# Stick-breaking attention: key blocks 1 to 3 pre-summed for the first key block's remainder

A Trainium2 kernel in raw Bass, reviewed for correctness before it was run.

## The reference

~~~python
import jax, jax.numpy as jnp
from jax import lax
import numpy as np
D_MODEL = 1024
BATCH = 1
SEQ = 512
DEPTH = 2
ATT_HEAD_DIM = 64
ATT_DIM = D_MODEL // 2
ATT_HEADS = ATT_DIM // ATT_HEAD_DIM
Q_BLOCK = 128
CONV_DIM = D_MODEL // 2
CONV_WIDTH = 3
POOL_WINDOWS = (2, 4, 8, 16)
N_POOL_GROUPS = len(POOL_WINDOWS)
POOL_DIM = D_MODEL // 2
POOL_GROUP_DIM = POOL_DIM // N_POOL_GROUPS
N_BRANCHES = 3
BRANCH_DIM = D_MODEL // 2
IN_COLS = 3 * ATT_DIM + 3 * CONV_DIM + POOL_DIM + N_BRANCHES * D_MODEL
PEER_HEADS = 8
N_KEYS = 128
N_EXPERTS = N_KEYS * N_KEYS
PEER_QUERY_DIM = 256
PEER_HALF_DIM = PEER_QUERY_DIM // 2
PEER_TOPK = 16
PEER_TOKEN_CHUNK = 128
PLE_DIM = 256
RMS_EPS = 1e-6
kernel_name = "hybrid_stickbreak_conv_pool_peer"
def rmsnorm(x, g):
    xf = x.astype(jnp.float32)
    y = xf * lax.rsqrt(jnp.mean(xf * xf, axis=-1, keepdims=True) + RMS_EPS)
    return (y * g.astype(jnp.float32)).astype(x.dtype)
def stick_breaking_attention(q, k, v):
    b, h, s, dh = q.shape
    nb = s // Q_BLOCK
    scale = dh ** -0.5
    q_blocks = q.reshape(b, h, nb, Q_BLOCK, dh).transpose(2, 0, 1, 3, 4)
    k_pos = jnp.arange(s)
    def block(args):
        blk, q_blk = args
        q_pos = blk * Q_BLOCK + jnp.arange(Q_BLOCK)
        mask = k_pos[None, :] < q_pos[:, None]
        z = jnp.einsum('bhqd,bhkd->bhqk', q_blk, k).astype(jnp.float32) * scale
        log_beta = jax.nn.log_sigmoid(z)
        log_stay = jnp.where(mask, jax.nn.log_sigmoid(-z), 0.0)
        log_remain = lax.cumsum(log_stay, axis=3, reverse=True) - log_stay
        w = jnp.where(mask, jnp.exp(log_beta + log_remain), 0.0)
        return jnp.einsum('bhqk,bhkd->bhqd', w.astype(v.dtype), v)
    out = lax.map(block, (jnp.arange(nb), q_blocks))
    return out.transpose(1, 2, 0, 3, 4).reshape(b, h, s, dh)
def causal_short_conv(u, w):
    s = u.shape[1]
    up = jnp.pad(u, ((0, 0), (CONV_WIDTH - 1, 0), (0, 0)))
    return sum(w[j] * up[:, j:j + s] for j in range(CONV_WIDTH))
def causal_pool_mixer(u, pool_w):
    s = u.shape[1]
    pos = jnp.arange(s)
    outs = []
    for gi, win in enumerate(POOL_WINDOWS):
        ug = u[..., gi * POOL_GROUP_DIM:(gi + 1) * POOL_GROUP_DIM].astype(jnp.float32)
        cs = jnp.cumsum(ug, axis=1)
        shifted = jnp.pad(cs, ((0, 0), (win, 0), (0, 0)))[:, :s]
        count = jnp.minimum(pos + 1, win).astype(jnp.float32)
        pooled = (cs - shifted) / count[None, :, None] - ug
        outs.append(jnp.einsum('bsc,cd->bsd', pooled.astype(u.dtype), pool_w[gi]))
    return jnp.concatenate(outs, axis=-1)
def peer_ffn(xn, w_query, sub_keys, expert_u, expert_v):
    b, s, d = xn.shape
    q = jnp.einsum('bsd,dn->bsn', xn, w_query).reshape(b, s, PEER_HEADS, 2, PEER_HALF_DIM)
    scores = jnp.einsum('bshpc,hpkc->bshpk', q, sub_keys).astype(jnp.float32)
    half_vals, half_idx = lax.top_k(scores, PEER_TOPK)
    cand_vals = (half_vals[..., 0, :, None] + half_vals[..., 1, None, :]).reshape(
        b, s, PEER_HEADS, PEER_TOPK * PEER_TOPK)
    cand_idx = (half_idx[..., 0, :, None] * N_KEYS + half_idx[..., 1, None, :]).reshape(
        b, s, PEER_HEADS, PEER_TOPK * PEER_TOPK)
    top_vals, top_pos = lax.top_k(cand_vals, PEER_TOPK)
    expert_idx = jnp.take_along_axis(cand_idx, top_pos, axis=-1)
    gates = jax.nn.softmax(top_vals, axis=-1)
    n_chunks = (b * s) // PEER_TOKEN_CHUNK
    n_sel = PEER_HEADS * PEER_TOPK
    xc = xn.reshape(n_chunks, PEER_TOKEN_CHUNK, d)
    ic = expert_idx.reshape(n_chunks, PEER_TOKEN_CHUNK, n_sel)
    gc = gates.reshape(n_chunks, PEER_TOKEN_CHUNK, n_sel).astype(xn.dtype)
    def chunk(args):
        x_t, i_t, g_t = args
        u = jnp.take(expert_u, i_t, axis=0)
        act = jax.nn.gelu(jnp.einsum('ted,td->te', u, x_t)) * g_t
        return jnp.einsum('te,ted->td', act, jnp.take(expert_v, i_t, axis=0))
    return lax.map(chunk, (xc, ic, gc)).reshape(b, s, d)
def setup_inputs(seed: int = 0) -> dict:
    key = jax.random.key(seed)
    ks = jax.random.split(key, 20)
    def nrm(k, shape, scale):
        return jax.random.normal(k, shape, jnp.float32) * scale
    return {
        "x": nrm(ks[0], (BATCH, SEQ, D_MODEL), 1.0),
        "p": nrm(ks[1], (DEPTH, BATCH, SEQ, PLE_DIM), 1.0),
        "norm_mix": 1.0 + nrm(ks[2], (DEPTH, D_MODEL), 0.02),
        "w_in": nrm(ks[3], (DEPTH, D_MODEL, IN_COLS), D_MODEL ** -0.5),
        "q_norm": 1.0 + nrm(ks[4], (DEPTH, ATT_HEAD_DIM), 0.02),
        "k_norm": 1.0 + nrm(ks[5], (DEPTH, ATT_HEAD_DIM), 0.02),
        "conv_w": nrm(ks[6], (DEPTH, CONV_WIDTH, CONV_DIM), CONV_WIDTH ** -0.5),
        "pool_w": nrm(ks[7], (DEPTH, N_POOL_GROUPS, POOL_GROUP_DIM, POOL_GROUP_DIM), POOL_GROUP_DIM ** -0.5),
        "pool_scale": 1.0 + nrm(ks[8], (DEPTH, POOL_DIM), 0.02),
        "w_branch": nrm(ks[9], (DEPTH, N_BRANCHES, BRANCH_DIM, D_MODEL), BRANCH_DIM ** -0.5),
        "w_out": nrm(ks[10], (DEPTH, D_MODEL, D_MODEL), D_MODEL ** -0.5),
        "norm_ffn": 1.0 + nrm(ks[11], (DEPTH, D_MODEL), 0.02),
        "w_query": nrm(ks[12], (DEPTH, D_MODEL, PEER_HEADS * PEER_QUERY_DIM), D_MODEL ** -0.5),
        "sub_keys": nrm(ks[13], (DEPTH, PEER_HEADS, 2, N_KEYS, PEER_HALF_DIM), PEER_HALF_DIM ** -0.5),
        "expert_u": nrm(ks[14], (DEPTH, N_EXPERTS, D_MODEL), D_MODEL ** -0.5),
        "expert_v": nrm(ks[15], (DEPTH, N_EXPERTS, D_MODEL), PEER_HEADS ** -0.5),
        "norm_ple": 1.0 + nrm(ks[16], (DEPTH, D_MODEL), 0.02),
        "w_ple_gate": nrm(ks[17], (DEPTH, D_MODEL, D_MODEL), D_MODEL ** -0.5),
        "w_ple_proj": nrm(ks[18], (DEPTH, PLE_DIM, D_MODEL), PLE_DIM ** -0.5),
    }
def reference(x, p, norm_mix, w_in, q_norm, k_norm, conv_w, pool_w, pool_scale, w_branch,
              w_out, norm_ffn, w_query, sub_keys, expert_u, expert_v, norm_ple,
              w_ple_gate, w_ple_proj):
    b, s, _ = x.shape
    splits = np.cumsum([ATT_DIM, ATT_DIM, ATT_DIM, CONV_DIM, CONV_DIM, CONV_DIM, POOL_DIM])
    h = x
    for i in range(DEPTH):
        xn = rmsnorm(h, norm_mix[i])
        proj = jnp.einsum('bsd,dn->bsn', xn, w_in[i])
        q, k, v, cb, cc, cu, pu, gate_logits = jnp.split(proj, splits, axis=-1)
        def heads(t):
            return t.reshape(b, s, ATT_HEADS, ATT_HEAD_DIM).transpose(0, 2, 1, 3)
        qh = rmsnorm(heads(q), q_norm[i])
        kh = rmsnorm(heads(k), k_norm[i])
        att = stick_breaking_attention(qh, kh, heads(v))
        att = att.transpose(0, 2, 1, 3).reshape(b, s, ATT_DIM)
        conv = cb * causal_short_conv(cc * cu, conv_w[i])
        pool = causal_pool_mixer(pu, pool_w[i]) * pool_scale[i]
        branches = jnp.stack([att, conv, pool], axis=2)
        branch_d = jnp.einsum('bsjc,jcd->bsjd', branches, w_branch[i])
        gates = jax.nn.sigmoid(gate_logits.reshape(b, s, N_BRANCHES, D_MODEL))
        mixed = jnp.sum(gates * branch_d, axis=2)
        h = h + jnp.einsum('bsd,de->bse', mixed, w_out[i])
        h = h + peer_ffn(rmsnorm(h, norm_ffn[i]), w_query[i], sub_keys[i], expert_u[i], expert_v[i])
        ple_gate = jax.nn.sigmoid(jnp.einsum('bsd,de->bse', rmsnorm(h, norm_ple[i]), w_ple_gate[i]))
        h = h + ple_gate * jnp.einsum('bsr,rd->bsd', p[i], w_ple_proj[i])
    return h
_drawn_inputs = setup_inputs
def setup_inputs(seed=0):
    import zlib
    import numpy as np
    out = dict(_drawn_inputs(seed))
    spreads = {}
    factors = {'q_norm': 4.365, 'k_norm': 4.07, 'pool_scale': 2.696, 'norm_ple': 32.829}
    for name, (base, spread) in spreads.items():
        noise = np.random.default_rng([zlib.crc32(name.encode()), seed]).standard_normal(out[name].shape)
        drawn = base * np.exp(spread * noise) if base else spread * noise
        out[name] = __import__('jax').numpy.asarray(drawn.astype(out[name].dtype))
    for name, factor in factors.items():
        out[name] = (out[name] * factor).astype(out[name].dtype)
    return out
~~~

## The kernel before

This version passed the check below.

Parts that the change does not touch are left out, as marked.

~~~python
import concourse.bass as bass
from concourse import mybir
from contextlib import ExitStack, contextmanager
P = 128
D, SEQ, DEPTH = 1024, 512, 2
DC = D // P
DH, SCALE_ROOT = 64, 8.0
NBLK = SEQ // P
PAIRS = 4
GROUPS = 4
NB = 3
HP, NK, TOPK = 16, 128, 16
PH = HP // 2
SLOTS = PH * TOPK
EPS = 1e-6
RING, RAW, AHEAD = 8, 4, 4
EG = 4
NG = NK // EG
MT = 3
M = MT * P
N_MIX = 0
N_GATE = N_MIX + 8 * PAIRS
N_BR = N_GATE + NB * DC
N_OUT = N_BR + NB * DC // 2
N_QRY = N_OUT + DC
N_U = N_QRY + HP
N_V = N_U + NK
N_PT = N_V + NK
N_PLE = N_PT + 4
T = N_PLE + DC
assert T % RING == 0 and N_U % RING == 4 and N_V % RING == 4
EARLY = 15
LAST_E = 2 * (EARLY - 1)
X_ODD = N_U + EARLY * EG
X_END = X_ODD + 12 * (EARLY - 1)
assert X_END + 7 * EG == N_PT and NG == 2 * EARLY + 2
TURNS = ((12, 8), (12, 19), (9, 29))
HOT_E, POOL_E, LAST_T = 36, 124, 116
EXP_TAIL = 110
V_MIX = 0
V_BR = V_MIX + 8 * PAIRS
V_OUT = V_BR + NB * DC
V_QRY = V_OUT + DC
V_ADD = V_QRY + HP
V_ALL = V_ADD + DC
X_READ = (NB + 2) * (DC - 1)
A_U = NB * DC
EARLY_PJ = 4
A_PLE = A_U + NK
A_ALL = A_PLE + DC
assert V_ALL % 4 == 0
C_GAIN = 0
C_QG = C_GAIN + DEPTH * 3 * DC
C_KG = C_QG + DEPTH
C_CW = C_KG + DEPTH
C_PS = C_CW + DEPTH * GROUPS * 3
C_WIN = C_PS + DEPTH * GROUPS
C_CNT = C_WIN + GROUPS
C_EPS = C_CNT + GROUPS * 16
C_QEPS = C_EPS + 1
NVEC = C_QEPS + 1
TB = 32
NTB = M // TB
QUADS = M // 4
HOT_END = HOT_E + QUADS * 2 // 3
HOT_PARTS = ((HOT_E, (EARLY * EG - HOT_E) // 8), (EARLY * EG, (HOT_END - EARLY * EG) // 8))
assert TB // 4 == DC and HOT_END < EXP_TAIL < LAST_T and (POOL_E - AHEAD) % 8 == 0
def quads_at(e):
    k = (e - HOT_E) % 8
    first = (e - HOT_E) // 8 * 12 + k // 2 * 3 + k % 2 * 2
    return range(first, first + 2 - k % 2)
DVE_LAYER, DVE_PAIR, DVE_TURN = 205, 12, 2
LOWEST = -3.0e38
class Steps:
    def __init__(self, eng, sem, passed):
        self.eng, self.sem, self.base, self.k, self.passed = eng, sem, 0, 0, passed
    def link(self, ins, apart=False):
        self.k += 1
        ins.then_inc(self.sem, 1)
        self.eng.wait_ge(self.sem, self.base + self.k)
        if apart:
            self.eng.sem_inc(self.passed, 1)
    @contextmanager
    def loop(self, trips, per, start=0):
        base, k = self.base, self.k
        with self.eng.Fori(start, start + trips) as i:
            self.base, self.k = i * per + (base + k - start * per), 0
            yield i
            assert self.k == per, f"steps in this loop: {self.k}"
        self.base, self.k = base, k + trips * per
def trunk_kernel(nc, xT, stream, keys, vec, out):
    f32, f32r, u32 = mybir.dt.float32, mybir.dt.float32r, mybir.dt.uint32
    ALU, ACT, AX = mybir.AluOpType, mybir.ActivationFunctionType, mybir.AxisListType
    gate_table = nc.dram_tensor("gate_table", (NTB, P, NK * TB), f32, kind="Internal").ap()
    early = nc.dram_tensor("early", (P, NK, SEQ), f32, kind="Internal").ap()
# ... lines 96 to 103 left out
    KB = 1024
# ... lines 105 to 124 left out
    brh = sb("brh", o_x, [P, 2, GROUPS, SEQ], f32r)
    brl = sb("brl", o_x + 16 * KB, [P, 2, GROUPS, SEQ], f32r)
    sq = sb("sq", o_t + 39 * KB, [P, 2, SEQ])
    sqs = sb("sqs", o_t + 36 * KB, [P, SEQ])
    rs = [sb("rs_mix", o_t + 29 * KB // 2, [P, SEQ]), sb("rs_ffn", o_t + 36 * KB + 512, [P, SEQ]), sb("rs_ple", o_t + 8 * KB, [P, SEQ])]
    rs2 = sb("rs2", o_t + 12800, [P, SEQ])
    rsT = sb("rsT", o_c + 3776, [P, NBLK])
    xn = [sb(f"xn{c}", o, [P, SEQ]) for c, o in enumerate(
        [o_r + 24 * KB + 2 * KB * c for c in range(4)] + [o_t + 32 * KB, o_t + 34 * KB, o_t + 39 * KB, o_t + 41 * KB])]
    def packed(name, off, dt=f32):
        return [sb(f"{name}{s}", off + 4 * sum(SEQ - z * P for z in range(s)), [P, SEQ - s * P], dt) for s in range(NBLK)]
    attS = [packed(f"attS{h}_", o_r + 5 * KB * h) for h in range(2)]
    attSl = [packed(f"attSl{h}_", o_r + 5 * KB * h, f32r) for h in range(2)]
    attW = [packed(f"attW{h}_", o_r + 5 * KB * h) for h in range(2)]
    attSh = [packed(f"attSh{h}_", o_r + (10 + 5 * h) * KB, f32r) for h in range(2)]
    vT = sb("vT", o_t + 33 * KB // 2, [P, SEQ])
    qrs = sb("qrs", o_r + 20 * KB, [P, SEQ])
    ksq = sb("ksq", o_r + 22 * KB, [P, SEQ])
    qb = sb("qb", o_r + 24 * KB, [P, SEQ])
    kb = sb("kb", o_r + 26 * KB, [P, SEQ])
    vb = sb("vb", o_r + 28 * KB, [P, NBLK, P])
    ccb = sb("ccb", o_r + 30 * KB, [P, SEQ])
    uc = sb("uc", o_t, [P, 2 + SEQ])
    pw = sb("pw", o_t + 2112, [P, 5, 16 + SEQ])
    pfirst = sb("pfirst", o_t + 2112 + 10560, [P, 16])
    pv = sb("pv", o_r + 20 * KB, [P, SEQ])
    ph = sb("ph", o_r + 24 * KB, [P, SEQ], f32r)
    pl = sb("pl", o_r + 22 * KB, [P, SEQ], f32r)
    BR = sb("BR", o_b, [P, NB, GROUPS, SEQ])
    G3 = sb("G3", o_r, [P, NB, DC, SEQ])
    mh = sb("mh", o_r + 16 * KB, [P, DC, SEQ], f32r)
# ... lines 156 to 160 left out
    SC = sb("SC", o_t, [P, NBLK, HP, NK])
# ... lines 162 to 179 left out
    LB = sb("LB", o_r + 24 * KB, [P, 2, 4, 2, NK], f32r)
# ... lines 181 to 201 left out
    with ctx:
        banks = ctx.enter_context(nc.psum_tensor("banks", [P, 8, SEQ], f32))
# ... lines 204 to 208 left out
        def sem(name):
            return ctx.enter_context(nc.semaphore(name))
# ... lines 211 to 222 left out
        const_ready = sem("const_ready")
        passed = sem("passed")
        sq_ready, sq_used, root_ready = sem("sq_ready"), sem("sq_used"), sem("root_ready")
        xn_ready, xh_ready, xl_ready, x_read = sem("xn_ready"), sem("xh_ready"), sem("xl_ready"), sem("x_read")
        rs_ready, rs_turned = sem("rs_ready"), sem("rs_turned")
        gate_scaled, ple_scaled, pj_out = sem("gate_scaled"), sem("ple_scaled"), sem("pj_out")
        ple_added = sem("ple_added")
        scale_ready, square_ready = sem("scale_ready"), sem("square_ready")
        qk_sq, qk_ssq, qk_root, qk_ready = sem("qk_sq"), sem("qk_ssq"), sem("qk_root"), sem("qk_ready")
        v_turned, v_ready = sem("v_turned"), sem("v_ready")
        def two(name):
            return [sem(f"{name}{h}") for h in range(2)]
        z_ready, abs_ready, ln_ready, sp_ready = two("z_ready"), two("abs_ready"), two("ln_ready"), two("sp_ready")
        sp_masked, arg_ready, w_ready, w_masked = two("sp_masked"), two("arg_ready"), two("w_ready"), two("w_masked")
        sp_hi, sp_lo, signs_ready = two("sp_hi"), two("sp_lo"), sem("signs_ready")
        pv_ready, pv_taken = sem("pv_ready"), sem("pv_taken")
        pooled, pooled_hi, pooled_lo = sem("pooled"), sem("pooled_hi"), sem("pooled_lo")
        br_hi, br_lo, mix_ready, mix_hi, mix_lo = sem("br_hi"), sem("br_lo"), sem("mix_ready"), sem("mix_hi"), sem("mix_lo")
        sc_high = sem("sc_high")
        keys_hi, keys_lo, qh_ready, scores_out, sc_ready = sem("keys_hi"), sem("keys_lo"), sem("qh_ready"), sem("scores_out"), sem("sc_ready")
        top_ready, ex_ready, slots_ready, turned, tabs_ready = sem("top_ready"), sem("ex_ready"), sem("slots_ready"), sem("turned"), sem("tabs_ready")
        found_ready = sem("found_ready")
        hot_ready, hot_added, gates_low = sem("hot_ready"), sem("hot_added"), sem("gates_low")
        hot_used = sem("hot_used")
        staged = sem("staged")
        table_out = [sem("table_out0"), sem("table_out1")]
        gate_in = [sem("gate_in0"), sem("gate_in1")]
        early_in, early_out = [sem("early_in0"), sem("early_in1")], [sem("early_out0"), sem("early_out1")]
        a_ready, ah_ready, al_ready = sem("a_ready"), sem("ah_ready"), sem("al_ready")
        exp_ready, dve_step, pool_step = two("exp_ready"), sem("dve_step"), sem("pool_step")
        block = ctx.enter_context(nc.Block())
        def score_bank(k):
            return 6 if k == HP - 2 else 4 - k % 2 * 2
        def late_bank(m):
            return bank[(1, 0, 7, 3)[m - EARLY_PJ]]
# ... lines 258 to 291 left out
        def _(pool):
# ... lines 293 to 304 left out
            pool.affine_select(out=negtri[:, :], in_=negones[:, :], compare_op=ALU.is_ge, fill=0.0,
                               base=0, pattern=[[-1, P]], channel_multiplier=1).then_inc(const_ready, 1)
            def keep_later(buf, sb_, done):
                d = buf[sb_][:, 0:P]
                pool.affine_select(out=d, in_=d, compare_op=ALU.is_gt, fill=0.0,
                                   base=0, pattern=[[1, P]], channel_multiplier=-1).then_inc(done, 1)
            def gather_squares(o):
                pool.wait_ge(sq_ready, o * DC + 2)
                pool.tensor_tensor(sqs[:, :], sq[:, 0, :], sq[:, 1, :], ALU.add).then_inc(sq_used, 2)
                for c in range(2, DC - 1):
                    pool.wait_ge(sq_ready, o * DC + c + 1)
                    pool.wait_ge(sq_used, 2 + o * DC + c)
                    pool.tensor_tensor(sqs[:, :], sqs[:, :], sq[:, c % 2, :], ALU.add).then_inc(sq_used, 1)
            gather_squares(0)
            with pool.Fori(0, DEPTH) as l:
                with pool.Fori(0, PAIRS) as b:
                    a = l * (4 * PAIRS) + b * 4
                    for h in range(2):
                        for i, s in enumerate(reversed(range(NBLK))):
                            pool.wait_ge(sp_ready[h], a + i + 1)
                            apart(pool)
                            keep_later(attS[h], s, sp_masked[h])
                    for h in range(2):
                        for i, s in enumerate(reversed(range(NBLK))):
                            pool.wait_ge(w_ready[h], a + i + 1)
                            apart(pool)
                            keep_later(attW[h], s, w_masked[h])
                gather_squares(l * 3 + 1)
                def split(k, i=0):
                    n = l * T + i * 8 + k
                    pool.wait_ge(hi_split, n + 1)
                    pool.tensor_tensor(lo[k % RING][:, :], raw[k % RAW][:, :], hi[k % RING][:, :].bitcast(f32),
                                       ALU.subtract).then_inc(lo_split, 1)
                pool.wait_ge(lo_split, RAW + l * T + N_U + AHEAD)
                apart(pool)
                with pool.Fori(0, (POOL_E - AHEAD) // 8) as c:
                    for k in range(8):
# ... lines 342 to 367 left out
        def _(act):
# ... lines 369 to 375 left out
            def split(l, k, i=0):
# ... lines 377 to 379 left out
                act.wait_ge(tile_done, n + 1)
                act.activation(hi[k % RING][:, 0:w], raw[k % RAW][:, 0:w], ACT.Copy).then_inc(hi_split, 1)
            def square(l, k, c):
                if k == 0:
# ... lines 384 to 390 left out
            def round_h(l, k, c):
                gain = vt[:, bass.ds(l * (3 * DC) + C_GAIN + k * DC + c, 1)]
                act.activation(xh[:, c, :], hT[:, c, :], ACT.Copy, scale=gain).then_inc(xh_ready, 1)
            def root(l, k):
                act.wait_ge(sq_used, 2 + (l * 3 + k) * DC + DC)
# ... lines 396 to 409 left out
            act.wait_ge(const_ready, 1)
            act.activation(tri_r[:, :], negtri[:, :], ACT.Copy).then_inc(signs_ready, 1)
            act.activation(ones_r[:, :], negones[:, :], ACT.Copy).then_inc(signs_ready, 1)
            with act.Fori(0, DEPTH) as l:
                root(l, 0)
                act.wait_ge(scale_ready, l + 1)
                act.activation(rs2[:, :], rs[0][:, :], ACT.Square).then_inc(square_ready, 1)
                with act.Fori(0, PAIRS) as b:
# ... lines 418 to 431 left out
                    split(l, 6, b)
                    a = l * (4 * PAIRS) + b * 4
                    def decay(h):
                        for i, s in enumerate(in_turn):
                            act.wait_ge(abs_ready[h], a + i + 1)
                            act.activation(attS[h][s][:, :], attS[h][s][:, :], ACT.Exp, scale=-1.0)\
                               .then_inc(exp_ready[h], 1)
                    def logs(h):
                        for i, s in enumerate(reversed(range(NBLK))):
                            act.wait_ge(exp_ready[h], a + (1, 3, 3, 4)[i])
                            act.activation(attS[h][s][:, :], attS[h][s][:, :], ACT.Ln, bias=1.0)\
                               .then_inc(ln_ready[h], 1)
                    def high_sums(h):
                        for i, s in enumerate(reversed(range(NBLK))):
                            act.wait_ge(sp_masked[h], a + i + 1)
                            act.activation(attSh[h][s][:, :], attS[h][s][:, :], ACT.Copy).then_inc(sp_hi[h], 1)
                    def weights(h):
                        act.wait_ge(arg_ready[h], l * PAIRS + b + 1)
                        for s in reversed(range(NBLK)):
                            act.activation(attW[h][s][:, :], att[h][s], ACT.Exp).then_inc(w_ready[h], 1)
                    decay(0)
                    logs(0)
                    decay(1)
                    high_sums(0)
                    logs(1)
                    high_sums(1)
                    split(l, 7, b)
                    weights(0)
                    split(l, 8, b)
                    weights(1)
                    act.wait_ge(pooled, l * PAIRS + b + 1)
                    act.activation(ph[:, :], pv[:, :], ACT.Copy).then_inc(pooled_hi, 1)
                    split(l, 9, b)
                    split(l, 10, b)
# ... lines 466 to 479 left out
                for c in range(GROUPS):
                    act.wait_ge(x_read, l * X_READ + (NB - 1) * (DC - 1) + c + 1)
                    act.activation(brh[:, 0, c, :], BR[:, 0, c, :], ACT.Copy).then_inc(br_hi, 1)
                squash(NB - 1, DC - 1)
                split(l, N_GATE + DC - 1 + AHEAD, NB - 1)
                for j in range(NB):
# ... lines 486 to 489 left out
                    for c in range(GROUPS if j else 0):
                        act.activation(brh[:, j % 2, c, :], BR[:, j, c, :], ACT.Copy).then_inc(br_hi, 1)
                    if j > 0:
                        for k in range(DC // 2):
                            split(l, N_BR + (j - 1) * (DC // 2) + k + AHEAD)
                for m in range(DC):
                    if m % 2 == 0:
                        split(l, N_BR + DC + m // 2 + AHEAD)
                    act.wait_ge(mix_ready, l * DC + m + 1)
                    act.activation(mh[:, m, :], G3[:, 0, m, :], ACT.Copy).then_inc(mix_hi, 1)
                for m in range(DC):
                    split(l, N_OUT + m + AHEAD)
# ... lines 502 to 507 left out
                act.wait_ge(keys_in, l * 16 + 16)
                act.activation(keyhl[:, :, 0, :], keyraw[:, :, :], ACT.Copy).then_inc(keys_hi, 1)
                def take_scores(l, k):
                    act.wait_ge(scores_out, l * HP + k + 1)
# ... lines 512 to 515 left out
                def round_xn(c):
                    act.wait_ge(xn_ready, l * DC + c + 1)
                    if c < DC - 1:
                        act.wait_ge(x_read, l * X_READ + NB * (DC - 1) + c + 1)
                    act.activation(xh[:, c, :], xn[c][:, :], ACT.Copy).then_inc(xh_ready, 1)
                for k in range(HP):
                    if k == HP - 1:
                        for c in range(DC - 2):
                            round_xn(c)
                    act.wait_ge(tile_done, RING + l * T + N_QRY + k + 1)
                    act.activation(qh[:, k % 2, :], bank[k % 2][:, :], ACT.Copy).then_inc(qh_ready, 1)
                    if k == HP - 1:
                        round_xn(DC - 2)
# ... lines 529 to 550 left out
                def exponents(c):
                    act.wait_ge(top_ready, l * NBLK + c + 1)
                    act.activation(ex[:, :, :], ex[:, :, :], ACT.Exp, scale=rsT[:, c:c + 1]).then_inc(ex_ready, 1)
                for e in range(HOT_E):
# ... lines 555 to 584 left out
                def high(g, u):
                    act.wait_ge(a_ready, l * NG + g + 1)
                    act.activation(ah[:, u, :, :], af[:, :, :], ACT.Copy).then_inc(ah_ready, 1)
                for e in range(LAST_T, NK):
                    dense_gelu(N_U + e, e)
# ... lines 590 to 599 left out
                apart(act)
                def period(i, z, prep=True, ahead=True):
                    k0 = N_V + z * EG + AHEAD
                    split(l, k0, i)
# ... lines 604 to 618 left out
                for m in range(MT):
                    act.activation(vout[:, m, 0:SEQ], bank[m * 2][:, :], ACT.Copy).then_inc(vout_left, 1)
                def take_pj(m):
                    act.wait_ge(v_out, l * EARLY_PJ + m + 1)
                    act.activation(pj[:, m, :], bank[6 + m % 2][:, :], ACT.Copy).then_inc(pj_out, 1)
                def added(c):
                    act.wait_ge(dve_evac, 4 + l * V_ALL + V_ADD + c + 1)
# ... lines 626 to 669 left out
        def _(dve):
# ... lines 671 to 680 left out
            def split(l, k, i=0):
# ... lines 682 to 684 left out
                dve.tensor_tensor(lo[k % RING][:, 0:w], raw[k % RAW][:, 0:w],
                                  hi[k % RING][:, 0:w].bitcast(f32), ALU.subtract).then_inc(lo_split, 1)
            def inverse(l, k):
                dve.wait_ge(root_ready, l * 3 + k + 1)
                ins = dve.reciprocal(rs[k][:, :], rs[k][:, :])
                link(ins)
            def low_h(l, k, c, n):
                gain = vt[:, bass.ds(l * (3 * DC) + C_GAIN + k * DC + c, 1)]
                dve.wait_ge(xh_ready, n + c + 1)
                dve.scalar_tensor_tensor(xl[:, c, :], hT[:, c, :], gain, xh[:, c, :].bitcast(f32),
                                         ALU.mult, ALU.subtract).then_inc(xl_ready, 1)
            dve.wait_ge(vec_in, 16)
            dve.wait_ge(const_ready, 1)
# ... lines 698 to 705 left out
            with steps.loop(DEPTH, DVE_LAYER) as l:
# ... lines 707 to 710 left out
                with steps.loop(PAIRS, DVE_PAIR) as b:
# ... lines 712 to 719 left out
                    dve.tensor_tensor(kb[:, :], bank[1][:, :], rs[0][:, :], ALU.mult).then_inc(dve_evac, 1)
                    dve.wait_ge(qk_root, s1 * 2 + 1)
                    link(dve.reciprocal(qrs[:, :], qrs[:, :]))
                    dve.scalar_tensor_tensor(qb[:, :], qb[:, :], vt[:, bass.ds(l + C_QG, 1)], qrs[:, :],
                                             ALU.mult, ALU.mult).then_inc(qk_ready, 1)
                    dve.wait_ge(tile_done, n0 + 3)
                    dve.tensor_tensor(vT[:, :], bank[4][:, :], rs[0][:, :], ALU.mult).then_inc(dve_evac, 1)
                    dve.wait_ge(qk_root, s1 * 2 + 2)
                    link(dve.reciprocal(ksq[:, :], ksq[:, :]))
                    dve.scalar_tensor_tensor(kb[:, :], kb[:, :], vt[:, bass.ds(l + C_KG, 1)], ksq[:, :],
                                             ALU.mult, ALU.mult).then_inc(qk_ready, 1)
                    split(l, 5, b)
                    a = s1 * 4
                    def magnitudes(h):
                        for n, s in zip((2, 2, 3, 4), in_turn):
                            dve.wait_ge(z_ready[h], a + n)
                            dve.tensor_scalar(attS[h][s][:, :].bitcast(u32), att[h][s].bitcast(u32),
                                              0x7FFFFFFF, None, ALU.bitwise_and).then_inc(abs_ready[h], 1)
                    def softplus(h):
                        for i, s in enumerate(reversed(range(NBLK))):
                            dve.wait_ge(ln_ready[h], a + i + 1)
                            dve.scalar_tensor_tensor(attS[h][s][:, :], att[h][s], 0.0,
                                                     attS[h][s][:, :], ALU.max, ALU.add).then_inc(sp_ready[h], 1)
                    def low_sums(h):
                        for i, s in enumerate(reversed(range(NBLK))):
                            dve.wait_ge(sp_hi[h], a + i + 1)
                            dve.tensor_tensor(attSl[h][s][:, :], attS[h][s][:, :],
                                              attSh[h][s][:, :].bitcast(f32), ALU.subtract).then_inc(sp_lo[h], 1)
                    def pool_tokens():
                        taken(4)
                        for w in range(GROUPS):
                            link(dve.tensor_tensor(pw[:, w + 1, 16:], pw[:, w, 16:], pw[:, w, 16 - (1 << w):16 + SEQ - (1 << w)],
                                                   ALU.add))
                        total = pw[:, bass.ds(b + 1, 1), :].rearrange("p a t -> p (a t)")
                        link(dve.scalar_tensor_tensor(pv[:, :], total[:, 16:], vt[:, bass.ds(b + C_WIN, 1)], pw[:, 0, 16:],
                                                      ALU.mult, ALU.subtract))
                        link(dve.tensor_tensor(pfirst[:, :], total[:, 16:32], vt[:, bass.ds(b * 16 + C_CNT, 16)], ALU.mult))
                        dve.tensor_tensor(pv[:, 0:16], pfirst[:, :], pw[:, 0, 16:32], ALU.subtract).then_inc(pooled, 1)
                    magnitudes(0)
                    magnitudes(1)
                    dve.wait_ge(tile_done, n0 + 4)
                    dve.tensor_tensor(pw[:, 0, 16:], bank[0][:, :], rs[0][:, :], ALU.mult).then_inc(dve_evac, 1)
                    softplus(0)
                    low_sums(0)
                    split(l, 6, b)
                    dve.wait_ge(tile_done, n0 + 5)
                    dve.wait_ge(square_ready, l + 1)
                    dve.tensor_tensor(ccb[:, :], bank[1][:, :], rs2[:, :], ALU.mult).then_inc(dve_evac, 1)
                    softplus(1)
                    low_sums(1)
                    split(l, 7, b)
                    pool_tokens()
                    dve.wait_ge(v_turned, s1 + 1)
                    dve.tensor_copy(vb[:, :, :].rearrange("p s c -> p (s c)"), bank[2][:, :]).then_inc(v_ready, 1)
                    split(l, 8, b)
                    dve.wait_ge(pooled_hi, s1 + 1)
                    dve.tensor_tensor(pl[:, :], pv[:, :], ph[:, :].bitcast(f32), ALU.subtract).then_inc(pooled_lo, 1)
                    taken(5)
                    dve.wait_ge(tile_done, n0 + 6)
                    dve.tensor_tensor(uc[:, 2:2 + SEQ], bank[0][:, :], ccb[:, :], ALU.mult).then_inc(dve_evac, 1)
                    taken(6)
                    y = BR[:, 1, bass.ds(b, 1), :].rearrange("p a t -> p (a t)")
                    def tap(j):
                        return vt[:, bass.ds(l * (GROUPS * 3) + b * 3 + (C_CW + j), 1)]
                    link(dve.tensor_scalar(y, uc[:, 0:SEQ], tap(0), None, ALU.mult))
                    split(l, 9, b)
                    for j in range(1, 3):
                        link(dve.scalar_tensor_tensor(y, uc[:, j:j + SEQ], tap(j), y, ALU.mult, ALU.add))
                    link(dve.tensor_tensor(y, y, rs[0][:, :], ALU.mult))
                    dve.wait_ge(tile_done, n0 + 7)
                    dve.tensor_tensor(y, bank[1][:, :], y, ALU.mult).then_inc(dve_evac, 1)
                    dve.wait_ge(pv_ready, s1 + 1)
                    dve.tensor_copy(BR[:, 0, bass.ds(b, 1), :].rearrange("p a t -> p (a t)"), bank[2][:, :])\
                       .then_inc(pv_taken, 1)
# ... lines 794 to 811 left out
                def mixed_low(m):
                    dve.wait_ge(mix_hi, l * DC + m + 1)
                    dve.tensor_tensor(ml[:, m, :], G3[:, 0, m, :], mh[:, m, :].bitcast(f32), ALU.subtract).then_inc(mix_lo, 1)
                for m in range(DC - 1):
                    scale_gate(NB - 1, m)
# ... lines 817 to 821 left out
                for j in range(NB):
                    for m in range(DC):
# ... lines 824 to 835 left out
                        if j:
# ... lines 837 to 840 left out
                            else:
                                add.then_inc(mix_ready, 1)
                                if m:
                                    mixed_low(m - 1)
                mixed_low(DC - 1)
                for m in range(DC):
                    dve.wait_ge(tile_done, RING + l * T + N_OUT + m + 1)
                    dve.tensor_tensor(hT[:, m, :], hT[:, m, :], bank[m % 2][:, :], ALU.add).then_inc(dve_evac, 1)
                    if m < DC - 1:
                        split(l, N_OUT + m + AHEAD)
                    low_h(l, 1, m, l * (4 * DC) + DC)
                split(l, N_OUT + DC - 1 + AHEAD)
                dve.wait_ge(keys_hi, l + 1)
                dve.tensor_tensor(keyhl[:, :, 1, :], keyraw[:, :, :], keyhl[:, :, 0, :].bitcast(f32), ALU.subtract).then_inc(keys_lo, 1)
                def low_xn(c):
                    dve.wait_ge(xh_ready, l * (4 * DC) + 2 * DC + c + 1)
                    dve.tensor_tensor(xl[:, c, :], xn[c][:, :], xh[:, c, :].bitcast(f32), ALU.subtract).then_inc(xl_ready, 1)
                def take_scores(k):
                    dve.wait_ge(sc_high, l * HP + k + 1)
# ... lines 860 to 895 left out
                def select(c):
# ... lines 897 to 926 left out
                    for z, eq in ((0, eqi), (1, eqj)):
# ... lines 928 to 931 left out
                        link(dve.tensor_reduce(slot3[:, z, :, :], eq[:, :, :, :], AX.X, ALU.add))
                    dve.wait_ge(ex_ready, l * NBLK + c + 1)
                    link(dve.tensor_reduce(ssum[:, 0, :], ex[:, :, :], AX.X, ALU.add))
                    link(dve.reciprocal(ssum[:, 1, :], ssum[:, 0, :]))
# ... lines 936 to 947 left out
                def one_hots(n):
# ... lines 949 to 951 left out
                    dve.tensor_tensor(found[:, u, :, :, :], iota[:, :].unsqueeze(1).unsqueeze(1).to_broadcast(two),
                                      tabs[:, 0:2, cut].unsqueeze(3).to_broadcast(two), ALU.is_equal).then_inc(found_ready, 1)
                    if n >= 2:
                        add_low(n - 2)
# ... lines 956 to 960 left out
                def add_low(n):
                    t, q = n // DC, n % DC
                    dve.wait_ge(staged, l * QUADS + (n + 1))
                    cells = stage[t % 2][:, :, q * 4:q * 4 + 4]
                    dve.tensor_tensor(cells, cells, hot_pair[n % 2][:, 0], ALU.add).then_inc(hot_added, 1)
                for n in range(QUADS):
                    one_hots(n)
# ... lines 968 to 998 left out
                def begin(g, u, turn):
                    dve.wait_ge(al_ready, l * NG + g)
                    gated(g, u, turn)
                def period(i, z, prep=True, opens=False, taken=False):
                    k0 = N_V + z * EG + AHEAD
                    g = i * 2 + z + 1
# ... lines 1005 to 1018 left out
                    for r in range(4):
# ... lines 1020 to 1023 left out
                        dve.scalar_tensor_tensor(acc[:, :], vrow[r][:, :], aval[:, z, r:r + 1], acc[:, :],
                                                 ALU.mult, ALU.add).then_inc(axpy_done, 1)
                        if not opens and not taken:
                            split(l, k0 + r, i)
# ... lines 1028 to 1050 left out
                def add_values(c):
                    dve.wait_ge(turned_back, l * DC + c + 1)
                    dve.tensor_tensor(hT[:, c, :], hT[:, c, :], bank[2 * c % 6 + c // 3 % 2][:, :], ALU.add).then_inc(dve_evac, 1)
                def low_value(c):
                    low_h(l, 2, c, l * (4 * DC) + 3 * DC)
# ... lines 1056 to 1077 left out
                for m in range(DC):
# ... lines 1079 to 1087 left out
                    link(dve.tensor_tensor(pj[:, m, :], pj[:, m, :] if m < EARLY_PJ else late_bank(m)[:, :], ge[:, m % 2, :], ALU.mult))
                    dve.tensor_tensor(hT[:, m, :], hT[:, m, :], pj[:, m, :], ALU.add).then_inc(ple_added, 1)
                    if m < DC - 2:
                        split(l, N_PLE + m + AHEAD)
# ... lines 1092 to 1096 left out
        def _(pe):
# ... lines 1098 to 1101 left out
            def three(out_ap, w, mov_h, mov_l, first, last):
# ... lines 1103 to 1105 left out
                return ins
            def dense(l, k, out_ap, mov, i=0, after=None, half=None, late=None, signal=False):
                if half != 1:
                    pe.wait_ge(lo_split, RAW + l * T + i * 8 + k + 1)
# ... lines 1110 to 1119 left out
            def last_sums(o):
# ... lines 1121 to 1123 left out
                pe.matmul(bank[6][:, :], ones[:, :], sq[:, 1, :], start=False, stop=True,
                          skip_group_check=True).then_inc(sq_used, 1)
            with pe.Fori(0, DEPTH) as l:
                def pair(b, first):
                    s1 = l * PAIRS + b
                    v0 = l * V_ALL + b * 8
                    def taken(n):
                        pe.wait_ge(dve_evac, v0 + 4 + n)
                    def mix(k, to, half=None):
                        opening = first and k == 0
                        dense(l, k, bank[to][:, :], (xh, xl), b, (xl_ready, l * (4 * DC)) if opening else None, half,
                              late=l * 3 if opening else None)
                    def ssq(z):
                        pe.wait_ge(qk_sq, s1 * 2 + z + 1)
                        pe.matmul(bank[2 + z][:, :], headones[:, :], ksq[:, :], start=True, stop=True).then_inc(qk_ssq, 1)
                    def score(h, s, opens):
                        r = h * DH
                        pe.matmul(att[h][s], kb[r:r + DH, s * P:(s + 1) * P], qb[r:r + DH, s * P:SEQ],
                                  start=opens, stop=True, skip_group_check=True).then_inc(z_ready[h], 1)
                    def remain(h):
                        for i, s in enumerate(reversed(range(NBLK))):
                            pe.wait_ge(sp_lo[h], s1 * 4 + i + 1)
                            for j in range(s, NBLK):
                                for part in (attSh, attSl):
                                    ins = pe.matmul(att[h][s][:, (j - s) * P:], (tri_r if j == s else ones_r)[:, :],
                                                    part[h][j][:, :], start=False, stop=True, skip_group_check=True)
                        ins.then_inc(arg_ready[h], 1)
                    def weigh_both():
                        for h in range(2):
                            pe.wait_ge(w_masked[h], s1 * 4 + 4)
                        for s in range(NBLK):
                            for h in range(2):
                                r = h * DH
                                ins = pe.matmul(bank[2][r:r + DH, s * P:SEQ], vb[:, s, r:r + DH], attW[h][s][:, :],
                                                start=s == 0, stop=s == NBLK - 1, skip_group_check=True)
                        return ins
                    taken(-2)
                    mix(0, 0)
                    taken(0)
                    mix(1, 1)
                    pe.wait_ge(pv_taken, s1 + 1)
                    if not first:
                        ssq(0)
# ... lines 1167 to 1175 left out
                    taken(3)
                    pe.wait_ge(qk_ready, s1 * 2 + 2)
                    for s in in_turn:
                        for h in range(2):
# ... lines 1180 to 1184 left out
                    remain(1)
                    pe.wait_ge(w_ready[0], s1 * 4 + 4)
                    for s in range(NBLK):
                        ins = pe.transpose(bank[2][:, s * P:(s + 1) * P], vT[:, s * P:(s + 1) * P], ident[:, :])
                    ins.then_inc(v_turned, 1)
                    taken(5)
                    mix(6, 1)
                    pe.wait_ge(v_ready, s1 + 1)
                    weigh_both().then_inc(pv_ready, 1)
                    pe.wait_ge(pooled_lo, s1 + 1)
                    pe.wait_ge(lo_split, RAW + l * T + b * 8 + 8)
                    three(bank[3][:, :], (7, 0), ph[:, :], pl[:, :], True, True).then_inc(tile_done, 1)
                pair(0, True)
                with pe.Fori(1, PAIRS) as b:
# ... lines 1199 to 1203 left out
                for j in range(NB):
                    for m in range(DC):
# ... lines 1206 to 1209 left out
                        for c in range(GROUPS):
                            if m == 0:
                                pe.wait_ge(br_lo, (l * NB + j) * GROUPS + c + 1)
                            ins = three(bank[m % 2][:, :], (k % RING, (m % 2 * GROUPS + c) * P), brh[:, j % 2, c, :],
                                        brl[:, j % 2, c, :], c == 0, c == GROUPS - 1)
                        ins.then_inc(tile_done if m % 2 else half_out, 1)
                for m in range(DC):
                    pe.wait_ge(dve_evac, 4 + l * V_ALL + V_OUT + m - 1)
# ... lines 1218 to 1282 left out
                experts(LAST_T, NK - LAST_T)
                def values(i, z, first=False, last=False):
                    pe.wait_ge(al_ready, l * NG + i * 2 + z + 1)
                    for k in range(EG):
# ... lines 1287 to 1384 left out
def kernel(**inputs):
# ... lines 1386 to 1407 left out
    aps = [nc.dram_tensor(f"in_{k}", v.shape, mybir.dt.from_np(v.dtype), kind="ExternalInput").ap() for k, v in ins.items()]
    out = nc.dram_tensor("out_0", (P, DC, SEQ), mybir.dt.float32, kind="ExternalOutput").ap()
# ... lines 1410 to 1414 left out
~~~

## The change

For key block 0, the sum over later keys took three all-ones products, one per later block, each with a high and a low part. The change first adds the masked softplus tiles of blocks 1 to 3 into one `rest` tile per head. It splits that tile into float32r high and low parts and applies two matmuls over queries 128 to 511. This removes four matmuls per head and pair, at the cost of one masked copy, two adds and one split. The new tiles reuse the space of the query and key scratch buffers, which are idle at that point.

~~~diff
--- before.py
+++ after.py
@@ -68,9 +68,9 @@
 def quads_at(e):
     k = (e - HOT_E) % 8
     first = (e - HOT_E) // 8 * 12 + k // 2 * 3 + k % 2 * 2
     return range(first, first + 2 - k % 2)
-DVE_LAYER, DVE_PAIR, DVE_TURN = 205, 12, 2
+DVE_LAYER, DVE_PAIR, DVE_TURN = 213, 14, 2
 LOWEST = -3.0e38
 class Steps:
     def __init__(self, eng, sem, passed):
         self.eng, self.sem, self.base, self.k, self.passed = eng, sem, 0, 0, passed
@@ -136,8 +136,11 @@
     attS = [packed(f"attS{h}_", o_r + 5 * KB * h) for h in range(2)]
     attSl = [packed(f"attSl{h}_", o_r + 5 * KB * h, f32r) for h in range(2)]
     attW = [packed(f"attW{h}_", o_r + 5 * KB * h) for h in range(2)]
     attSh = [packed(f"attSh{h}_", o_r + (10 + 5 * h) * KB, f32r) for h in range(2)]
+    rest = [sb(f"rest{h}", o_r + 20 * KB + 3 * KB * h, [P, 3 * P]) for h in range(2)]
+    restl = [sb(f"restl{h}", o_r + 20 * KB + 3 * KB * h, [P, 3 * P], f32r) for h in range(2)]
+    resth = [sb(f"resth{h}", o_r + 43 * KB // 2 + 3 * KB * h, [P, 3 * P], f32r) for h in range(2)]
     vT = sb("vT", o_t + 33 * KB // 2, [P, SEQ])
     qrs = sb("qrs", o_r + 20 * KB, [P, SEQ])
     ksq = sb("ksq", o_r + 22 * KB, [P, SEQ])
     qb = sb("qb", o_r + 24 * KB, [P, SEQ])
@@ -234,8 +237,9 @@
             return [sem(f"{name}{h}") for h in range(2)]
         z_ready, abs_ready, ln_ready, sp_ready = two("z_ready"), two("abs_ready"), two("ln_ready"), two("sp_ready")
         sp_masked, arg_ready, w_ready, w_masked = two("sp_masked"), two("arg_ready"), two("w_ready"), two("w_masked")
         sp_hi, sp_lo, signs_ready = two("sp_hi"), two("sp_lo"), sem("signs_ready")
+        rest_begun, rest_ready, rest_hi, rest_lo = two("rest_begun"), two("rest_ready"), two("rest_hi"), two("rest_lo")
         pv_ready, pv_taken = sem("pv_ready"), sem("pv_taken")
         pooled, pooled_hi, pooled_lo = sem("pooled"), sem("pooled_hi"), sem("pooled_lo")
         br_hi, br_lo, mix_ready, mix_hi, mix_lo = sem("br_hi"), sem("br_lo"), sem("mix_ready"), sem("mix_hi"), sem("mix_lo")
         sc_high = sem("sc_high")
@@ -322,8 +326,11 @@
                     for h in range(2):
                         for i, s in enumerate(reversed(range(NBLK))):
                             pool.wait_ge(sp_ready[h], a + i + 1)
                             apart(pool)
+                            if s == 1:
+                                pool.affine_select(out=rest[h][:, 0:P], in_=attS[h][s][:, 0:P], compare_op=ALU.is_gt, fill=0.0,
+                                                   base=0, pattern=[[1, P]], channel_multiplier=-1).then_inc(rest_begun[h], 1)
                             keep_later(attS[h], s, sp_masked[h])
                     for h in range(2):
                         for i, s in enumerate(reversed(range(NBLK))):
                             pool.wait_ge(w_ready[h], a + i + 1)
@@ -444,8 +451,11 @@
                     def high_sums(h):
                         for i, s in enumerate(reversed(range(NBLK))):
                             act.wait_ge(sp_masked[h], a + i + 1)
                             act.activation(attSh[h][s][:, :], attS[h][s][:, :], ACT.Copy).then_inc(sp_hi[h], 1)
+                        act.wait_ge(rest_begun[h], l * PAIRS + b + 1)
+                        act.wait_ge(rest_ready[h], l * PAIRS + b + 1)
+                        act.activation(resth[h][:, :], rest[h][:, :], ACT.Copy).then_inc(rest_hi[h], 1)
                     def weights(h):
                         act.wait_ge(arg_ready[h], l * PAIRS + b + 1)
                         for s in reversed(range(NBLK)):
                             act.activation(attW[h][s][:, :], att[h][s], ACT.Exp).then_inc(w_ready[h], 1)
@@ -739,19 +749,28 @@
                         for i, s in enumerate(reversed(range(NBLK))):
                             dve.wait_ge(ln_ready[h], a + i + 1)
                             dve.scalar_tensor_tensor(attS[h][s][:, :], att[h][s], 0.0,
                                                      attS[h][s][:, :], ALU.max, ALU.add).then_inc(sp_ready[h], 1)
+                    def add_rests(h):
+                        dve.wait_ge(sp_masked[h], a + 3)
+                        link(dve.tensor_tensor(rest[h][:, P:], attS[h][1][:, P:], attS[h][2][:, :], ALU.add))
+                        dve.tensor_tensor(rest[h][:, 2 * P:], rest[h][:, 2 * P:], attS[h][3][:, :], ALU.add)\
+                           .then_inc(rest_ready[h], 1)
                     def low_sums(h):
                         for i, s in enumerate(reversed(range(NBLK))):
                             dve.wait_ge(sp_hi[h], a + i + 1)
                             dve.tensor_tensor(attSl[h][s][:, :], attS[h][s][:, :],
                                               attSh[h][s][:, :].bitcast(f32), ALU.subtract).then_inc(sp_lo[h], 1)
+                        dve.wait_ge(rest_hi[h], s1 + 1)
+                        dve.tensor_tensor(restl[h][:, :], rest[h][:, :], resth[h][:, :].bitcast(f32),
+                                          ALU.subtract).then_inc(rest_lo[h], 1)
                     def pool_tokens():
                         taken(4)
                         for w in range(GROUPS):
                             link(dve.tensor_tensor(pw[:, w + 1, 16:], pw[:, w, 16:], pw[:, w, 16 - (1 << w):16 + SEQ - (1 << w)],
                                                    ALU.add))
                         total = pw[:, bass.ds(b + 1, 1), :].rearrange("p a t -> p (a t)")
+                        dve.wait_ge(arg_ready[0], s1 + 1)
                         link(dve.scalar_tensor_tensor(pv[:, :], total[:, 16:], vt[:, bass.ds(b + C_WIN, 1)], pw[:, 0, 16:],
                                                       ALU.mult, ALU.subtract))
                         link(dve.tensor_tensor(pfirst[:, :], total[:, 16:32], vt[:, bass.ds(b * 16 + C_CNT, 16)], ALU.mult))
                         dve.tensor_tensor(pv[:, 0:16], pfirst[:, :], pw[:, 0, 16:32], ALU.subtract).then_inc(pooled, 1)
@@ -759,14 +778,16 @@
                     magnitudes(1)
                     dve.wait_ge(tile_done, n0 + 4)
                     dve.tensor_tensor(pw[:, 0, 16:], bank[0][:, :], rs[0][:, :], ALU.mult).then_inc(dve_evac, 1)
                     softplus(0)
+                    add_rests(0)
                     low_sums(0)
                     split(l, 6, b)
                     dve.wait_ge(tile_done, n0 + 5)
                     dve.wait_ge(square_ready, l + 1)
                     dve.tensor_tensor(ccb[:, :], bank[1][:, :], rs2[:, :], ALU.mult).then_inc(dve_evac, 1)
                     softplus(1)
+                    add_rests(1)
                     low_sums(1)
                     split(l, 7, b)
                     pool_tokens()
                     dve.wait_ge(v_turned, s1 + 1)
@@ -1142,12 +1163,16 @@
                                   start=opens, stop=True, skip_group_check=True).then_inc(z_ready[h], 1)
                     def remain(h):
                         for i, s in enumerate(reversed(range(NBLK))):
                             pe.wait_ge(sp_lo[h], s1 * 4 + i + 1)
-                            for j in range(s, NBLK):
+                            for j in range(s, NBLK if s else 1):
                                 for part in (attSh, attSl):
                                     ins = pe.matmul(att[h][s][:, (j - s) * P:], (tri_r if j == s else ones_r)[:, :],
                                                     part[h][j][:, :], start=False, stop=True, skip_group_check=True)
+                        pe.wait_ge(rest_lo[h], s1 + 1)
+                        for part in (resth, restl):
+                            ins = pe.matmul(att[h][0][:, P:], ones_r[:, :], part[h][:, :], start=False, stop=True,
+                                            skip_group_check=True)
                         ins.then_inc(arg_ready[h], 1)
                     def weigh_both():
                         for h in range(2):
                             pe.wait_ge(w_masked[h], s1 * 4 + 4)
~~~

## The check

The check is the build for the chip, then a run in the instruction-level simulator with its race detector on. The run must end, and the outputs must be finite and agree with the reference within bounds. The ways it can end:

A. it passes
B. a data race: two accesses to the same memory (SBUF, PSUM or DRAM) that nothing orders, a PSUM bank conflict among them
C. a semaphore race: a wait that different increments can meet, or an increment or clear that is not ordered with a wait and can change what the wait sees
D. deadlock or hang: instructions wait on each other for ever, whether the build finds the cycle, the simulator stops, or the run times out
E. NaN or inf turns up in an output or on the way
F. wrong values: finite, but they differ from the reference by more than the check allows
G. a read of memory that was never written or still holds another tile's data, or an access out of bounds
H. the build refuses the kernel: no space, an operand or instruction that the hardware rules do not allow, or a check of the builder such as low-precision accumulation
I. the chip stops the program with an error

## The review, before the run

**Algebra and shapes.** `attS[h][s]` holds queries from `s*P` on, so its widths are 512, 384, 256 and 128.
- `rest[:, 0:P]` is masked block 1.
- `rest[:, P:]` is block 1 from column P (256 wide) plus all of block 2 (256).
- `rest[:, 2*P:]` adds block 3 (128).
- The target `att[h][0][:, P:]` is 384 wide, and its columns are the same queries.
- `range(s, NBLK if s else 1)` keeps the triangular product for block 0 and leaves blocks 1 to 3 unchanged. `ones_r` comes from `negones`, so the sign is unchanged.

**Masked inputs.** Pool masks in the order 3, 2, 1, 0. `dve.wait_ge(sp_masked[h], a + 3)` therefore covers blocks 3, 2 and 1. Column block 0 of `rest` comes from Pool's own select, which uses the same pattern as `keep_later`. No part of `rest` stays unwritten: ACT waits for both `rest_begun` and `rest_ready` before it copies all 384 columns.

**Overlaid memory (offsets from `o_r`).** `rest0` is 20–21.5 KB, `resth0` 21.5–23, `rest1` 23–24.5 and `resth1` 24.5–26. They lie over `qrs`/`pv` (20–22), `ksq`/`pl` (22–24) and `qb`/`ph` (24–26).
- `qrs` and `ksq` are last read by DVE before the second `qk_ready`. The scores wait for that, and softplus follows the scores.
- `qb` is read by PE in `score`. `magnitudes(1)` waits up to `z_ready[1]` = a+4. The last score issued is for h = 1, so all eight are done before `add_rests(1)` reaches 24 KB.
- `pv` over `rest0`/`resth0`: the added `dve.wait_ge(arg_ready[0], s1 + 1)` follows PE's last read.
- `ph` over `rest1`/`resth1`: ACT has already passed `arg_ready[1]` in `weights(1)`.
- `pl` over `resth0`/`rest1`: DVE waits `pooled_hi`, which ACT raises after that same `arg_ready[1]`.
- `kb`, `vb` and `ccb` start at 26 KB and are not touched.

**Counts.** Each of the four new semaphore pairs rises once per head and pair, and every wait asks for `s1 + 1` or its equal. `arg_ready` still rises once, now on the last `restl` matmul. `add_rests` has one `link`, so two per pair: 12 + 2 = 14 and 205 + 4·2 = 213. Both builder assertions hold.

**Deadlock.** ACT runs `decay(1)` before `high_sums(0)`, and DVE has finished `magnitudes(1)` before `softplus(0)`. The new chain is softplus → Pool mask → DVE add → ACT high → DVE low → PE, with no back edge. The `arg_ready[0]` wait is weaker than the existing `v_turned` wait just after `pool_tokens`, because the transposes behind `v_turned` follow `remain(1)`.

**PSUM.** `att[h][0]` already has its bits set by the score matmuls, and the new products use `start=False`. All softplus reads for a head precede its first `sp_lo`, so no DVE read overlaps the new writes. ACT reads only after `arg_ready`.

**Dtypes and numerics.** `resth` and `restl` are written as float32r by ACT and DVE, as `attSh` and `attSl` are. The sums are fp32 before the split. The rounding change is of order 1e-7, so only a very close top-k tie could notice it.

**Least trusted place.** Two write-after-read pairs on one engine have no semaphore between them.
- On Pool, the select into `rest` reads `attS[h][1][:, 0:P]`, and the next `keep_later` overwrites it.
- On DVE, the second add reads `attS[h][3]`, and `low_sums` soon writes `attSl[h][3]` over it.

Both run in issue order on the same partitions, and each Pool core reads and writes only its own sixteen, but that is neither a wait nor a drain, so the detector may still refuse them. The stale-data hazard that the Trainium skill describes in its page on DVE perf modes is read-after-write. The one such pair here, the two adds on `rest`, carries a `link`. Completion in order on Pool also means that `sp_masked` covers the earlier select's read.

The bodies of `apart` and a few PE lines between the scores and `remain(1)` are not shown. The visible waits leave no gap that depends on them.

Chances: A 88%, B 6%, C 1%, D 2%, E 0.5%, F 1.5%, G 0.5%, H 0.5%, I 0%.

Forecast: A.

## The result

The version passed the check. It also gave the right result on a Trainium2 chip.

## An earlier try

An earlier version of this change failed with a data race:

~~~text
RaceCondition: Single-core race (core 0)
READ(attS0_1_101) without proper synchronization with prior op WRITE(attS0_1_101) which is DVE instruction #37, but this READ is only synchronized with DVE instructions through #36.
Prior Instruction I-6598 : DVE TensorScalarPtr wait:S[ln_ready0]>=R[DVE_tmp_6571] out=[dt.float32@attS0_1_101_set:[[384, 128], [1, 384]]] in=[dt.float32@banks_set+3072:[[4096, 128], [1, 384]], 0, dt.float32@attS0_1_101_set:[[384, 128], [1, 384]]] op0=AluOpType.max reverse0=False op1=AluOpType.add reverse1=False apply_transpose=False is_tensor_scalar_addr=False is_scalar_tensor_tensor=True is_tensor_tensor_scan=False negate_second_output=False  update:S[sp_ready0]++1
Current Instruction I-6602 : DVE TensorTensor wait:S[sp_masked0]>=R[DVE_tmp_6565] out=[dt.float32@rest0_132_set+128:[[384, 128], [1, 256]]] in=[dt.float32@attS0_1_101_set+128:[[384, 128], [1, 256]], dt.float32@attS0_2_102_set:[[256, 128], [1, 256]]] op=AluOpType.add  update:S[dve_step]++1
~~~

From that version to this one:

~~~diff
--- before.py
+++ after.py
@@ -745,19 +745,19 @@
                             dve.wait_ge(z_ready[h], a + n)
                             dve.tensor_scalar(attS[h][s][:, :].bitcast(u32), att[h][s].bitcast(u32),
                                               0x7FFFFFFF, None, ALU.bitwise_and).then_inc(abs_ready[h], 1)
                     def softplus(h):
                         for i, s in enumerate(reversed(range(NBLK))):
                             dve.wait_ge(ln_ready[h], a + i + 1)
                             dve.scalar_tensor_tensor(attS[h][s][:, :], att[h][s], 0.0,
                                                      attS[h][s][:, :], ALU.max, ALU.add).then_inc(sp_ready[h], 1)
                     def add_rests(h):
-                        dve.wait_ge(sp_masked[h], a + 2)
+                        dve.wait_ge(sp_masked[h], a + 3)
                         link(dve.tensor_tensor(rest[h][:, P:], attS[h][1][:, P:], attS[h][2][:, :], ALU.add))
                         dve.tensor_tensor(rest[h][:, 2 * P:], rest[h][:, 2 * P:], attS[h][3][:, :], ALU.add)\
                            .then_inc(rest_ready[h], 1)
                     def low_sums(h):
                         for i, s in enumerate(reversed(range(NBLK))):
                             dve.wait_ge(sp_hi[h], a + i + 1)
                             dve.tensor_tensor(attSl[h][s][:, :], attS[h][s][:, :],
                                               attSh[h][s][:, :].bitcast(f32), ALU.subtract).then_inc(sp_lo[h], 1)
                         dve.wait_ge(rest_hi[h], s1 + 1)
~~~

## Which parts matter

Each of these was run through the same check:

- the change without its part at lines 748 to 754 (from `def pool_tokens():`) of the kernel before: deadlocked ("DeadlockException: Deadlock detected! / simulate(): machine quiescent with 47 timeline(s) still parked — deadlock: /   core 0 I-10406: parked on DeviceAcquire { device: Engine { engine: PE, component: WAIT_STAGE }, role: OTHER, parts: DeviceParts { mask: 65535, mode: 0 } }")
- the change without its part at lines 1146 to 1150 (from `for j in range(s, NBLK):`) of the kernel before: passed the check

## Why

**The first add of `add_rests`.** `dve.tensor_tensor(rest[h][:, P:], attS[h][1][:, P:], attS[h][2][:, :], ALU.add)` reads block 1 only from column P on. Pool masks only columns 0 to P-1 of each block. The block 1 bytes that this add reads were therefore last written by DVE itself, in `softplus`.

Issue order on DVE does not close that read-after-write. The path that does runs through Pool:
- The block 1 softplus is third in `reversed(range(NBLK))`, so it raises `sp_ready[h]` to a+3.
- Pool's third trip passes `pool.wait_ge(sp_ready[h], a + i + 1)` at a+3, runs `keep_later`, and raises `sp_masked[h]` to a+3.
- DVE's `dve.wait_ge(sp_masked[h], a + 3)` waits for exactly that.

The earlier try waited for a+2. That count covers the masked columns of blocks 3 and 2, which are the only masked data the two adds read. It proves the softplus only as far as block 2. The detector said so: the read of `attS0_1_101` "is only synchronized with DVE instructions through #36", while the write was #37, the `TensorScalarPtr` that raises `sp_ready0`. One count made the difference.

**`rest` and its two parts.** Columns 0 to P-1 come from Pool and the others from DVE. ACT waits for both `rest_begun` and `rest_ready` before it writes `resth`. DVE waits for `rest_hi` before it writes `restl` over `rest`. The second add reads the first one's output, and `link` stands between them.

**Supply of `rest_lo`.** In code order, `low_sums(h)` on DVE ends with the `restl` subtract, which raises `rest_lo[h]`. In `remain(h)`, after the loop over `sp_lo`, PE waits at `pe.wait_ge(rest_lo[h], s1 + 1)`. The run without the part at lines 748 to 754 deadlocked with an entry parked on PE's wait stage. By the diff's line numbers, two insertions fall there: the `restl` subtract and the `arg_ready[0]` wait. Only the loss of the subtract takes away an increment. PE then waits for a count that nothing raises, so `arg_ready` never comes and ACT cannot get past its wait in `weights`.

**Reuse of the scratch space.** `pv` (20–22 KB) lies over `rest0` and part of `resth0`, which PE reads in `remain(0)`. The added `dve.wait_ge(arg_ready[0], s1 + 1)` stands before the first write of `pv`. The older `v_turned` wait comes after `pool_tokens()`, too late to protect it. In the lines shown, no other wait orders that overwrite, so dropping the added wait alone would leave it unordered unless a left-out PE line orders it; this was not run, because the run above removed it together with the subtract. `ph` and `pl` follow `arg_ready[1]` through ACT's `weights(1)` and `pooled_hi`.

**Values.** The run without the part at lines 1146 to 1150 kept the old per-block products on PE, still computed `rest`, and passed. In that run the new tiles therefore did no damage that the check found. The full version passed as well, so the outputs made with the pre-summed operand agree with the reference within the check's bounds.

**Step counts.** One `link` per `add_rests` and two calls per pair raise 12 to 14 per pair. Four pairs add 8 to 205, giving 213.

**Not settled.** No run isolates the `arg_ready[0]` wait, the `rest_begun` wait or the `link` between the two adds. The lines left out between the scores and `remain(1)` were not checked by reading.

## On a chip

This version also gave the right result on a Trainium2 chip, but that does not show that an unordered access would have shown itself there. The Trainium skill's page "VectorE: DVE Perf Modes" reports stale same-engine reads measured on trn2 between two consecutive Vector instructions with no semaphore, and says that one Vector instruction between them removed the effect. In the a+2 variant the block 0 softplus stands between the write and the add, so those measurements do not show what a chip would do with it. It was not run on a chip, and the detector's report is what counts.

## The review in hindsight

The forecast was right. The deciding steps were the overlay table, which tied `pv` to the added `arg_ready[0]` wait and `ph` and `pl` to `arg_ready[1]`, and the count of `sp_masked` against Pool's order 3, 2, 1, 0.

There is one real flaw. Under "Least trusted place" the review says of same-engine read-after-write: "The one such pair here, the two adds on `rest`, carries a `link`." There are others. `softplus` writes `attS[h][1][:, P:]` on DVE and the first add reads it on DVE; this is the pair on which the earlier try failed. The `restl` subtract likewise reads what DVE's adds wrote, ordered through `rest_ready` and `rest_hi`.

The review took `a + 3` as mask coverage alone ("covers blocks 3, 2 and 1"). Comparing columns would have shown the wait's other job: `keep_later` touches `[:, 0:P]`, while the add reads block 1 only from column P. The conclusion stood because the same count, through Pool's `sp_ready` wait, also proves the DVE write. The place named as least trusted, the two write-after-read pairs, drew no report.

## What to carry to other kernels

When an instruction reads bytes that its own engine wrote a few instructions earlier, find the semaphore wait or the explicit drain that proves that write finished; a wait on another engine can serve, but only at a count that includes it. Compare column ranges: a wait that covers every byte the other engine changed can still be one short for bytes that only the reader's own engine wrote. When scratch space is overlaid, place the reader's completion wait before the first new write, and check that an existing wait relied on for this does not come after that write.
